# A change to a kernel

A Trainium2 kernel in raw Bass for eight cores. Each change is traced through the code before it is run; then its result is given, and at the end why.

## The inputs

From the reference program:

~~~python
D_MODEL = 1024
BATCH = 1
SEQ = 512
DEPTH = 1
CHUNK = 64
Q_BLOCK = 128
DSA_WIDTH = D_MODEL // 2
DSA_HEAD_DIM = 64
DSA_HEADS = DSA_WIDTH // DSA_HEAD_DIM
IDX_HEADS = 8
IDX_DIM = 64
TOPK_MAX = 256
HG_WIDTH = D_MODEL - DSA_WIDTH
HG_DK = 128
HG_HEADS = HG_WIDTH // HG_DK
HG_DV = HG_WIDTH // HG_HEADS
D_FF = ((8 * D_MODEL // 3 + 255) // 256) * 256
ALPHA = (2.0 * DEPTH) ** 0.25
BETA = (8.0 * DEPTH) ** -0.25
LN_EPS = 1e-5
RMS_EPS = 1e-6
SPLIT_SIZES = (DSA_WIDTH, DSA_WIDTH, DSA_WIDTH, IDX_HEADS * IDX_DIM, IDX_DIM, IDX_HEADS,
               HG_HEADS * HG_DK, HG_HEADS * HG_DK, HG_WIDTH, HG_WIDTH)
D_PROJ = sum(SPLIT_SIZES)
kernel_name = "hybrid_dsa_hgrn2_deepnorm_block"
_drawn_inputs = setup_inputs
def setup_inputs(seed: int = 0) -> dict:
    key = jax.random.key(seed)
    keys = jax.random.split(key, 16)
    f32 = jnp.float32
    x = jax.random.normal(keys[0], (BATCH, SEQ, D_MODEL), f32)
    col_scale = []
    for j, s in enumerate(SPLIT_SIZES):
        col_scale.append(jnp.full((s,), BETA if j in (2, 8) else 1.0, f32))
    col_scale = jnp.concatenate(col_scale)
    w_in = jax.random.normal(keys[1], (DEPTH, D_MODEL, D_PROJ), f32) * (D_MODEL ** -0.5) * col_scale
    w_out = jax.random.normal(keys[2], (DEPTH, D_MODEL, D_MODEL), f32) * (D_MODEL ** -0.5) * BETA
    hg_lb_logits = 0.1 * jax.random.normal(keys[3], (DEPTH + 1, HG_HEADS * HG_DK), f32)
    hg_norm_g = 1.0 + 0.02 * jax.random.normal(keys[4], (DEPTH, HG_WIDTH), f32)
    ln1_g = 1.0 + 0.02 * jax.random.normal(keys[5], (DEPTH, D_MODEL), f32)
    ln1_b = 0.02 * jax.random.normal(keys[6], (DEPTH, D_MODEL), f32)
    w_gate = jax.random.normal(keys[7], (DEPTH, D_MODEL, D_FF), f32) * (D_MODEL ** -0.5) * BETA
    w_up = jax.random.normal(keys[8], (DEPTH, D_MODEL, D_FF), f32) * (D_MODEL ** -0.5) * BETA
    w_down = jax.random.normal(keys[9], (DEPTH, D_FF, D_MODEL), f32) * (D_FF ** -0.5) * BETA
    ln2_g = 1.0 + 0.02 * jax.random.normal(keys[10], (DEPTH, D_MODEL), f32)
    ln2_b = 0.02 * jax.random.normal(keys[11], (DEPTH, D_MODEL), f32)
    return {"x": x, "w_in": w_in, "w_out": w_out, "hg_lb_logits": hg_lb_logits,
            "hg_norm_g": hg_norm_g, "ln1_g": ln1_g, "ln1_b": ln1_b, "w_gate": w_gate,
            "w_up": w_up, "w_down": w_down, "ln2_g": ln2_g, "ln2_b": ln2_b}
def setup_inputs(seed=0):
    import zlib
    import numpy as np
    out = dict(_drawn_inputs(seed))
    spreads = {}
    factors = {'hg_lb_logits': 3.249,
     'hg_norm_g': 8.0,
     'ln1_g': 2.694,
     'ln1_b': 2.732,
     'ln2_g': 2.921,
     'ln2_b': 2.83}
    for name, (base, spread) in spreads.items():
        noise = np.random.default_rng([zlib.crc32(name.encode()), seed]).standard_normal(out[name].shape)
        drawn = base * np.exp(spread * noise) if base else spread * noise
        out[name] = __import__('jax').numpy.asarray(drawn.astype(out[name].dtype))
    for name, factor in factors.items():
        out[name] = (out[name] * factor).astype(out[name].dtype)
    return out
~~~

## The kernel

This version passes the check below. Parts that the changes do not touch are left out, as marked.

~~~python
from contextlib import ExitStack
import concourse.bass as bass
from concourse import mybir
F32 = mybir.dt.float32
F32R = mybir.dt.float32r
I32 = mybir.dt.int32
ALU = mybir.AluOpType
ACT = mybir.ActivationFunctionType
CORES = 8
P = 128
SEQ, D = 512, 1024
OWN = SEQ // CORES
PRIOR = SEQ - OWN
TILES = SEQ // P
KT = D // P
# ... lines 16 to 19 left out
CH = 64
# ... lines 21 to 23 left out
ALPHA = 2.0 ** 0.25
# ... lines 25 to 39 left out
SLABS = ([("in", "ik", 2048, 72)]
# ... lines 41 to 48 left out
NS = len(SLABS)
NDOWN = FT // 2
SPLIT = [n for n, s in enumerate(SLABS) if s[0] in ("in", "x")]
OWN_SLABS = [n for n, s in enumerate(SLABS) if s[0] == "own"]
VALUE0 = SLABS.index(("value", 3144, 0))
# ... lines 54 to 67 stand in the diff
            FREED.append((X_PLACE, None))
        FREED.append(place)
for m in USED:
    free((FREED[m][0], m))
    if SLABS[m][:3] == ("in", "dk", 768):
        free(*[(RING, DECAYED), (RING + 1, SCORED)])
    if SLABS[m][:3] == ("in", "dv", 0):
# ... lines 75 to 87 stand in the diff
    return 16 * sum(1 for m in range(n + 1) if slot_of(m) == slot_of(n) and m != X1)
UNITS = [(k, u, SLABS[n][1]) for k, n in enumerate(SPLIT) for u in range(2 if SLABS[n][3] == 256 else 1)]
# ... lines 90 to 104 stand in the diff
def slab_arrays(w_in, w_out, w_gate, w_up, w_down):
    import numpy as np
    rows = {"in": w_in[0].reshape(KT, P, -1), "out": w_out[0].reshape(KT, P, -1), "gate": w_gate[0].reshape(KT, P, -1),
            "up": w_up[0].reshape(KT, P, -1), "down": w_down[0].reshape(FT, P, -1)}
    made = {"in": [], "ik": [], "out": [], "ffn": [], "down": []}
    def beside(a, b):
        return np.stack([a, b], axis=1).transpose(2, 0, 1, 3).reshape(P, -1)
    for s in SLABS:
        if s[1] == "dv":
            made["in"].append(rows["in"][4 * s[2]:4 * s[2] + 4, :, 1024:1536].transpose(1, 0, 2).reshape(P, -1))
        elif s[0] == "in":
            w = rows["in"][:, :, s[2]:s[2] + s[3]]
            w = w.transpose(1, 0, 2)
            made["ik" if s[1] == "ik" else "in"].append(w.reshape(P, -1))
        elif s[0] == "value":
            made["in"].append(rows["in"][4 * s[2]:4 * s[2] + 4, :, s[1]:s[1] + 512].transpose(1, 0, 2).reshape(P, -1))
        elif s[0] == "own":
            two = rows["in"][2 * s[2]:2 * s[2] + 2]
            made["in"].append(beside(*(two[:, :, c:c + 512] for c in OWN_COLUMNS[s[1]])))
        elif s[0] == "out":
            two = rows["out"][OUT_TILES[2 * s[1]:2 * s[1] + 2]]
            made["out"].append(beside(two[:, :, 0:512], two[:, :, 512:D]))
        elif s[0] == "ffn":
            (c, w), n = CHUNKS[s[1]], ffn_tiles(s[1])
            tiles = FFN_TILES[n * s[2]:n * s[2] + n]
            made["ffn"].append(beside(rows["gate"][tiles][:, :, c:c + w], rows["up"][tiles][:, :, c:c + w]))
        elif s[0] == "down":
            two = rows["down"][2 * s[1]:2 * s[1] + 2]
            made["down"].append(beside(two[:, :, 0:512], two[:, :, 512:D]))
    return {name: np.ascontiguousarray(np.stack(v)) for name, v in made.items()}
def array_of(n):
    def name(m):
        kind = SLABS[m][0]
        return "ik" if SLABS[m][1] == "ik" else "in" if kind in ("own", "value") else kind
    return name(n), sum(1 for m in range(n) if name(m) == name(n))
def build(nc, first, absent, columns, params, slabs, out):
    with ExitStack() as ctx:
        def sem(name):
            return ctx.enter_context(nc.semaphore(name))
        top = [SCRATCH + 128]
        def at(name, shape, dt, offset):
            return nc.alloc_sbuf_tensor_at(name, shape, dt, offset=offset)
        def keep(name, shape, dt=F32):
            size = 4
            for s in shape[1:]:
                size *= s
            t = at(name, shape, dt, top[0])
            top[0] += (size + 31) // 32 * 32
            assert top[0] <= 229344, (name, top[0])
            return t
        ctx.enter_context(nc.sbuf_tensor("arena", [P, 56500], F32))
        ident = keep("ident", [P, P])
# ... lines 157 to 159 left out
        gone = keep("gone", [P, SEQ])
# ... lines 161 to 181 left out
        xT_at = top[0]
        xT_hi = keep("xT_hi", [P, KT, SEQ], F32R)
        xT_lo = keep("xT_lo", [P, KT, SEQ], F32R)
        raw_at = top[0]
        ring = [keep(f"ring{i}", [P, 2048]) for i in range(RING)]
        ring_lo = [at(f"ring_lo{i}", [P, 2048], F32R, raw_at + 8192 * i) for i in range(RING)]
# ... lines 188 to 194 stand in the diff
        hf_hi = w_hi_flat.rearrange("p (k c) -> p k c", c=512)
        xo_at = top[0]
        xo = keep("xo", [P, KT, OWN])
        kk_at = top[0]
        kkT = keep("kkT", [P, HG, SEQ])
        G_at = top[0]
        GT = keep("GT", [P, HG, SEQ])
        yT_at = top[0]
        yT = keep("yT", [P, KT, HG * OWN])
        kT_at = top[0]
        kT = keep("kT", [P, PAIRS, SEQ])
        v_at = top[0]
        vN = keep("vN", [P, TILES, 512])
        bm_at = top[0]
# ... lines 209 to 220 left out
        AT_at = top[0]
        AT = keep("AT", [P, TILES, HG, OWN])
        AT_lo = at("AT_lo", [P, TILES, HG * OWN], F32R, AT_at)
        AT_hi = at("AT_hi", [P, TILES, HG * OWN], F32R, hq_at)
        o_rms = keep("o_rms", [P, 2])
        hgT = keep("hgT", [P, HG, OWN])
        aT = at("aT", [P, PAIRS, OWN], F32, own_q_at)
        first_raw = at("first_raw", [P, KT, 1024], F32, kk_at)
        hf_raw, x_raw = first_raw[:, :, 0:512], first_raw[:, :, 512:1024]
        hf_lo = at("hf_lo", [P, KT, 1024], F32R, kk_at)
# ... lines 231 to 237 stand in the diff
        pT = at("pT", [P, PAIRS, TILES, P], F32, xT_at)
        ik_lo = at("ik_lo", [P, SEQ], F32R, ik2_at)
        ik_hi = at("ik_hi", [P, SEQ], F32R, bm_at + 4096)
        iq_parts = at("iq_parts", [P, PAIRS, 2, OWN], F32R, bm_at + 6144)
        iq_hi = at("iq_hi", [P, PAIRS, OWN], F32R, score_at)
        own_n = at("own_n", [P, 512], F32, bm_at + 2048)
        x1 = at("x1", [P, 512], F32, ik2_at)
        o_n = at("o_n", [P, 2, P], F32, score_at)
# ... lines 246 to 263 stand in the diff
            sem(s) for s in ("const_step", "ident_ready", "ident_r_ready", "consts_ready"))
        xT_hi_done, xT_lo_done, xo_ready = (sem(s) for s in ("xT_hi_done", "xT_lo_done", "xo_ready"))
        xt_ps, xt_out = sem("xt_ps"), sem("xt_out")
        unit_done, dv_done, unit_out = sem("unit_done"), sem("dv_done"), sem("unit_out")
        own_copied, own_ps, own_out = sem("own_copied"), sem("own_ps"), sem("own_out")
        iw_ready, iw_summed, ik_ready = sem("iw_ready"), sem("iw_summed"), sem("ik_ready")
        ik_hi_done, ik_lo_done, iq_step = sem("ik_hi_done"), sem("ik_lo_done"), sem("iq_step")
        idx_done, rel_done, acc_done, acc_shifted = (sem(s) for s in ("idx_done", "rel_done", "acc_done", "acc_shifted"))
        topk_step, mask_ready, mask_spread, bias_ready = (
            sem(s) for s in ("topk_step", "mask_ready", "mask_spread", "bias_ready"))
        lb_step, lb_exp = sem("lb_step"), sem("lb_exp")
        f_done, kk_done, ln_done, G_done = sem("f_done"), sem("kk_done"), sem("ln_done"), sem("G_done")
        suffix, own_kept, R_done, R_exp, kd_mul = (sem(s) for s in ("suffix", "own_kept", "R_done", "R_exp", "kd_mul"))
        prior_ps, prior_out = sem("prior_ps"), sem("prior_out")
        lev_sub, lev_exp, lev_mul, lev_ps, A_step = (
            sem(s) for s in ("lev_sub", "lev_exp", "lev_mul", "lev_ps", "A_step"))
        qg_exp, qg_mul = sem("qg_exp"), sem("qg_mul")
        A_hi_done, A_lo_done = sem("A_hi_done"), sem("A_lo_done")
        sq_done, rms_root, rms_done, o_normed, o_turned = (
            sem(s) for s in ("sq_done", "rms_root", "rms_done", "o_normed", "o_turned"))
        ln_root = sem("ln_root")
        hg_scaled, r_step = sem("hg_scaled"), sem("r_step")
        qk_done, masked, exp_done, rinv_done, normed = (
            sem(s) for s in ("qk_done", "masked", "exp_done", "rinv_done", "normed"))
        pT_done, pT_dve, pT_out, pv_done, aT_out = sem("pT_done"), sem("pT_dve"), sem("pT_out"), sem("pv_done"), sem("aT_out")
        sums_open, seeded, sum_half, ln_step, ln_norm = (sem(s) for s in ("sums_open", "seeded", "sum_half", "ln_step", "ln_norm"))
        stats_done, stats_spread = sem("stats_done"), sem("stats_spread")
        x1T_ps, x1T_act, x1T_dve, x1_step = sem("x1T_ps"), sem("x1T_act"), sem("x1T_dve"), sem("x1_step")
        silu_done, h_done, hT_out = (sem(s) for s in ("silu_done", "h_done", "hT_out"))
        last_step, stored, end_loaded = sem("last_step"), sem("stored"), sem("end_loaded")
        block = ctx.enter_context(nc.Block())
        def raw(n):
            s = slot_of(n)
            return ring[s][:] if s < RING else more[s - RING][:]
        def low(n):
            return x_nat_lo[:] if n == X1 else ring_lo[slot_of(n)][:]
        def wait_slab(eng, n):
            eng.wait_ge(slab_loaded[slot_of(n)], loaded(n))
# ... lines 302 to 331 left out
        def _(sp):
            def load(n):
# ... lines 334 to 347 left out
                if n == NS - 1:
                    sp.dma_start(raw(n)[:, 0:size // 2], slabs[name][row][:, 0:size // 2]).then_inc(slab_loaded[slot_of(n)], 16)
                    sp.dma_start(raw(n)[:, size // 2:size], slabs[name][row][:, size // 2:size]).then_inc(end_loaded, 16)
                else:
                    sp.dma_start(raw(n)[:, 0:size], slabs[name][row]).then_inc(slab_loaded[slot_of(n)], 16)
            for i, (a, b) in enumerate(FIRST):
                rows = first[a * P:b * P, :].rearrange("(p r) c -> p r c", r=b - a)
                sp.dma_start(first_raw[:, a:b, :], rows).then_inc(first_loaded[i], 16)
            sp.dma_start(small_t[:], columns).then_inc(small_loaded, 16)
            for n in range(OWN_SLABS[KT // 2]):
                load(n)
            sp.dma_start(gone[0:OWN, :], absent.partition_broadcast(OWN).rearrange("p a s -> p (a s)")
                         ).then_inc(gone_loaded, 16)
            for n in range(OWN_SLABS[KT // 2], NS):
                if n != X1:
                    load(n)
            sp.wait_ge(last_step, 3)
            sp.dma_start(out[:, 0:256], x1[:, 0:256]).then_inc(stored, 16)
            sp.wait_ge(stored, 32)
        @block.tensor
        def _(pe):
            mm, turn = nc.tensor.matmul, nc.tensor.transpose
            def three(o, a_hi, a_lo, b_hi, b_lo, first, end):
                mm(o, a_hi, b_hi, start=first, stop=False)
                mm(o, a_hi, b_lo, start=False, stop=False)
                return mm(o, a_lo, b_hi, start=False, stop=end)
# ... lines 374 to 386 stand in the diff
                pe.wait_ge(lo_done, k + 1)
                if kind == "dk":
                    pe.wait_ge(hf_out, HG)
                if kind == "y" and j < OF_KIND["y"][2]:
# ... lines 391 to 394 left out
                if kind == "y":
                    pe.wait_ge(A_lo_done, 1)
                    for part in range(2):
                        for i in range(TILES):
                            c = slice(i * 512 + (2 * u + part) * P, i * 512 + (2 * u + part + 1) * P)
                            last = three(ps[:, unit_bank(j), 256 * part:256 * part + 256], hi[:, c], lo[:, c],
                                         AT_hi[:, i, :], AT_lo[:, i, :], i == 0, i == TILES - 1)
                elif kind == "ik":
                    for kt in range(KT):
                        both = ik_w[:, kt * P:(kt + 1) * P]
                        mm(ps[:, IK_BANK, :], both, xT_hi[:, kt, :], start=kt == 0, stop=False)
                        last = mm(ps[:, IK_BANK, :], both, xT_lo[:, kt, :], start=False, stop=kt == KT - 1)
                else:
                    for kt in tiles:
                        c = slice((2 * kt + u) * P, (2 * kt + u + 1) * P)
# ... lines 410 to 413 left out
            def value_products(kts):
                for kt in kts:
                    k = UNITS[OF_KIND["dv"][2 * (kt // 4)]][0]
                    pe.wait_ge(lo_done, k + 1)
                    c = slice(kt % 4 * 512, kt % 4 * 512 + 512)
                    for i in range(TILES):
# ... lines 420 to 428 left out
                        if kt == KT - 1 and i < TILES - 1:
# ... lines 430 to 449 left out
            def index_weights():
                wait_slab(pe, SPLIT[0])
                pe.wait_ge(xo_ready, 1)
                for kt in range(KT):
                    half = kt % 2
# ... lines 455 to 457 left out
            def beside(o_bank, n, cols, rows, first, end, fresh=()):
                wait_slab(pe, n)
                for kk, stationary in enumerate(rows):
                    if fresh and fresh[kk] % 4 < 2:
                        pe.wait_ge(x1T_act, (0, 1, 4, 5).index(fresh[kk]) + 1)
                    elif fresh:
                        pe.wait_ge(x1T_dve, (2, 3, 6, 7).index(fresh[kk]) + 1)
# ... lines 465 to 498 left out
            def index():
                pe.wait_ge(iq_step, 5)
                pe.wait_ge(ik_lo_done, 1)
                pe.wait_ge(iw_ready, 1)
                for g in range(PAIRS):
                    two = iq_parts[:, g, :, :]
                    mm(ps[:, 4 + g, :], two, ik_hi[:], start=True, stop=False)
                    mm(ps[:, 4 + g, :], two, ik_lo[:], start=False, stop=True).then_inc(idx_done, 1)
# ... lines 507 to 518 left out
            def levels():
# ... lines 520 to 524 left out
                for pair in range(NL // 2):
                    bank, c = level_home(2 * pair)
                    for h in range(HG):
                        for l in (2 * pair, 2 * pair + 1):
# ... lines 529 to 532 left out
                            last = mm(o, X, second, start=True, stop=True)
                last.then_inc(lev_ps, 1)
            def values():
# ... lines 536 to 538 left out
                for g in range(2):
                    for kt in range(KT):
                        if g == 0 and kt % 2 == 0:
                            pe.wait_ge(unit_out, OF_KIND["y"][kt // 2] + 1)
                        for h in (2 * g, 2 * g + 1):
                            b, c = OWN * (h % 2), kt % 4 * 512 + h * P
                            last = mm(ps[b:b + OWN, 6, g * P:(g + 1) * P], yT[:, kt, h * OWN:(h + 1) * OWN],
                                      raw(VALUE0 + kt // 4)[:, c:c + P], start=kt == 0, stop=kt == KT - 1)
                        if g == 1 and kt % 4 == 3:
                            last.then_inc(slab_used, 1)
            def turn_values():
                pe.wait_ge(o_normed, 2)
                for g in range(2):
                    last = turn(ps[:, 6, 256 + g * P:256 + (g + 1) * P], o_n[:, g, :], ident[:])
# ... lines 553 to 560 left out
            def turn_p(g):
                pe.wait_ge(normed, g + 1)
                for j in range(TILES):
                    last = turn(ps[:, 2 + g % 2, j * P:(j + 1) * P], probs[:, g, j * P:(j + 1) * P], ident[:])
                last.then_inc(pT_done, 1)
            def weighted_values(g):
# ... lines 567 to 570 left out
                bank = 4 if g < 2 else 7
                pe.wait_ge(masked, 1 if g < 2 else PAIRS)
                pe.wait_ge(unit_out, OF_KIND["dv"][3] + 1)
                for j in range(TILES):
                    for h in (2 * g, 2 * g + 1):
                        b, q = OWN * (h % 2), OWN * AT_HALF[h]
                        last = mm(ps[b:b + OWN, bank, (g % 2) * OWN:(g % 2 + 1) * OWN], vN[:, j, h * DH:(h + 1) * DH],
# ... lines 578 to 586 stand in the diff
                for part in range(2):
                    one = ident_r[:]
                    mm(ps[:, SUM_BANK[s][part], 0:256].rearrange("p (a b) -> p a b", b=P), one,
                       one.unsqueeze(1).broadcast_to([P, 2, P]), start=True, stop=False).then_inc(sums_open, 1)
            def sums(s, n, rows, end):
                wait_slab(pe, n)
                steps = [(part, kk) for part in range(2) for kk in range(len(rows))]
                if n == NS - 1:
                    steps = [(part, kk) for kk in range(len(rows)) for part in range(2)]
                for part, kk in steps:
                    if n == NS - 1 and (part, kk) == (0, 1):
                        pe.wait_ge(end_loaded, 16)
                    for half in range(2):
                        a = (2 * kk + half) * 512 + 256 * part
                        last = mm(ps[OWN * half:OWN * (half + 1), SUM_BANK[s][part], 0:256], rows[kk], raw(n)[:, a:a + 256],
                                  start=False, stop=end and kk == len(rows) - 1)
                    if end and part == 0 and kk == len(rows) - 1:
                        last.then_inc(sum_half, 1)
                last.then_inc(slab_used, 1)
            def mix(i):
                if i == 0:
                    pe.wait_ge(seeded, 1)
                    pe.wait_ge(masked, PAIRS)
                if i < 2:
                    pe.wait_ge(aT_out, i + 1)
                else:
# ... lines 613 to 623 stand in the diff
            own_products(0)
            turn_x((2, 3))
            unit(dk[0])
            own_turned(0)
            unit(dk[1])
            index()
# ... lines 630 to 644 left out
            open_sums(0)
            values()
            weighted_values(0)
            weighted_values(1)
            weighted_values(2)
            weighted_values(3)
            mix(0)
            turn_values()
# ... lines 653 to 678 stand in the diff
                pe.wait_ge(hT_out, 8 * ((2 * q + 1) // 4 + 1))
                sums(1, DOWN0 + q, [hT[:, f, :] for f in (2 * q, 2 * q + 1)], q == NDOWN - 1)
        @block.scalar
        def _(act):
            def cp(o, i, scale=1.0):
                return nc.scalar.activation(o, i, ACT.Copy, scale=scale)
            def split_hi(k):
                n = SPLIT[k]
                if n != X1:
                    wait_slab(act, n)
                if k >= 3:
                    wait_used(act, SPLIT[k - 2])
                elif k:
                    act.wait_ge(hf_done, HG)
                if SLABS[n][1] == "ik":
# ... lines 694 to 710 stand in the diff
                    cp(xT_hi[:, kt, :], x_raw[:, kt, :]).then_inc(xT_hi_done, 1)
# ... lines 712 to 717 stand in the diff
                if kind == "dv" and g < TILES - 1:
                    act.wait_ge(dv_done, g + 1)
                else:
                    act.wait_ge(unit_done, j + 1)
                src = ps[:, unit_bank(j), :]
                if kind == "ik":
                    cp(ik2[0:OWN, :], src[0:OWN, :])
                    cp(half_sum[0:OWN, :], src[OWN:P, :]).then_inc(unit_out, 1)
                elif kind == "dk":
                    cp(kT[:, g, :], src).then_inc(unit_out, 1)
                elif kind == "dv":
                    if g == 0:
                        act.wait_ge(mask_ready, 1)
                    cp(vN[:, g, :], src).then_inc(unit_out, 1)
                else:
                    cp(yT[:, 2 * g:2 * g + 2, :], src.rearrange("p (i f) -> p i f", i=2)).then_inc(unit_out, 1)
            def x_out(i):
                act.wait_ge(xt_ps, i + 1)
                cp(x_nat[:, 512 * i:512 * (i + 1)], ps[:, 6 + i % 2, :]).then_inc(xt_out, 1)
            def own_copy(p):
# ... lines 738 to 740 left out
                cp(own_n[:], ps[:, 2, :]).then_inc(own_copied, 1)
            def turned_of(which):
                return ps[:, 3, :].rearrange("p (g k q) -> p g k q", k=2, q=OWN)[:, :, which % 2, :]
            def to_heads(p, scale):
# ... lines 745 to 747 left out
                cp(own_q[:], turned_of(p), scale).then_inc(own_out, 1)
            def load_table(function):
                nc.scalar.activation(warm[:], eps_ln[:], function)
            def seed():
                act.wait_ge(sums_open, 4)
                act.wait_ge(x1_step, 2)
                for part in range(2):
                    last = cp(ps[:, SUM_BANK[1][part], 0:256], x1[:, 256 * part:256 * (part + 1)], ALPHA)
# ... lines 756 to 760 left out
            def turned_p(g):
                act.wait_ge(pT_done, g - 1)
                cp(pT[:, g, :, :].rearrange("p j q -> p (j q)"), ps[:, 2 + g % 2, :]).then_inc(pT_out, 1)
# ... lines 764 to 769 left out
            for half in range(2):
                for odd in range(2):
                    last = cp(iw_parts[OWN * half:OWN * (half + 1), odd, :],
                              ps[OWN * odd:OWN * (odd + 1), IW_BANK, half:8:2], IDX_SCALE)
# ... lines 774 to 776 left out
            cp(ik_hi[:], ik2[:]).then_inc(ik_hi_done, 1)
# ... lines 778 to 787 left out
            cp(hqT[:], turned_of(HQ)).then_inc(own_out, 1)
# ... lines 789 to 796 left out
            cp(half_sum[0:OWN, :], acc[OWN:P, :]).then_inc(acc_shifted, 1)
# ... lines 798 to 810 left out
            act.wait_ge(prior_ps, 1)
            cp(AT[:, 0:2, :, :].rearrange("p i h t -> p (i h t)"), ps[:, 4, :])
            cp(AT[:, 2, :, :].rearrange("p h t -> p (h t)"), ps[:, 5, 0:256])
            cp(AT[0:OWN, 3, :, :].rearrange("p h t -> p (h t)"), ps[0:OWN, 5, 256:512]).then_inc(prior_out, 1)
# ... lines 815 to 821 stand in the diff
            exps(1)
            exps(2)
            exps(3)
            split_hi(6)
            for i in range(TILES):
# ... lines 827 to 832 stand in the diff
            turned_p(3)
            wait_used(act, VALUE0 + 1)
            for g in range(2):
                last = nc.scalar.activation(o_sq[:, g, :], ps[:, 6, g * P:(g + 1) * P], ACT.Square,
# ... lines 837 to 840 left out
            for part in range(2):
                act.wait_ge(pv_done, 2 * part + 2)
                cp(aT[:, 2 * part:2 * part + 2, :].rearrange("p g q -> p (g q)"), ps[:, (4, 7)[part], 0:128]
                   ).then_inc(aT_out, 1)
            def root(s):
                act.wait_ge(ln_step, 2 * s + 1)
                nc.scalar.activation(rstd[:, s:s + 1], moments[:, s, 1:2], ACT.Sqrt, bias=eps_ln[:, 0:1]
                                     ).then_inc(ln_root, 1)
# ... lines 849 to 862 stand in the diff
                if c >= 2:
                    act.wait_ge(h_done, c - 1)
                nc.scalar.activation(silu_n[OWN:P, c % 2, 0:w], ps[0:OWN, c % 2, 0:w], ACT.Silu).then_inc(silu_done, 1)
            for c in range(len(CHUNKS)):
# ... lines 867 to 873 left out
            act.dma_start(out[:, 256:512], x1[:, 256:512]).then_inc(stored, 16)
        @block.vector
        def _(dve):
            V = nc.vector
            def split_lo(k):
                n = SPLIT[k]
                dve.wait_ge(hi_done, k + 1)
                if SLABS[n][1] == "ik":
                    hi, lo = ik_parts(ik_w[:])
                    V.tensor_tensor(lo, ik_raw(n), hi.bitcast(F32), ALU.subtract).then_inc(lo_done, 1)
                    return
                V.tensor_tensor(low(n), raw(n), w_hi[:, k % 2, :].bitcast(F32), ALU.subtract
# ... lines 886 to 888 left out
            V.tensor_copy(ident_r[:], ident[:]).then_inc(ident_r_ready, 1)
# ... lines 890 to 892 left out
            for i, (a, b) in enumerate(FIRST):
# ... lines 894 to 897 left out
                V.tensor_tensor(hf_lo[:, a:b, 0:512], hf_raw[:, a:b, :], hf_hi[:, a:b, :].bitcast(F32), ALU.subtract
                                ).then_inc(first_lo, 1)
                for kt in range(a, b):
                    wait_x_hi(dve, kt)
                    V.tensor_tensor(xT_lo[:, kt, :], x_raw[:, kt, :], xT_hi[:, kt, :].bitcast(F32), ALU.subtract
                                    ).then_inc(xT_lo_done, 1)
            split_lo(0)
            dve.wait_ge(small_loaded, 16)
            V.tensor_tensor(lb_m[:], lb_l[:, 0, :], lb_l[:, 1, :], ALU.max).then_inc(lb_step, 1)
            dve.wait_ge(lb_step, 1)
            V.tensor_tensor(lb_e[:], lb_l, lb_m[:].unsqueeze(1).broadcast_to([P, 2, HG]), ALU.subtract).then_inc(lb_step, 1)
            dve.wait_ge(lb_exp, 1)
            V.tensor_tensor(lb_m[:], lb_e[:, 0, :], lb_e[:, 1, :], ALU.add).then_inc(lb_step, 1)
# ... lines 911 to 915 left out
            V.tensor_scalar(one_lb[:], lb[:], -1.0, 1.0, ALU.mult, ALU.add).then_inc(lb_step, 1)
            dve.wait_ge(unit_out, OF_KIND["ik"][0] + 1)
            V.tensor_tensor(ik2[OWN:P, :], ik2[0:OWN, :], half_sum[0:OWN, :], ALU.add).then_inc(ik_ready, 1)
            dve.wait_ge(ik_ready, 1)
            V.tensor_tensor(ik2[0:OWN, :], ik2[0:OWN, :], half_sum[0:OWN, :], ALU.add).then_inc(ik_ready, 1)
            split_lo(1)
            dve.wait_ge(ik_hi_done, 1)
            V.tensor_tensor(ik_lo[:], ik2[:], ik_hi[:].bitcast(F32), ALU.subtract).then_inc(ik_lo_done, 1)
            G4 = GT[:].rearrange("p h (c t) -> p h c t", t=CH)
            for h in range(HG):
                dve.wait_ge(ln_done, h + 1)
                dve.wait_ge(consts_ready, 1)
                V.tensor_tensor_scan(out=GT[:, h, :], data0=keep_state[:], data1=GT[:, h, :], initial=0.0,
                                     op0=ALU.mult, op1=ALU.add).then_inc(G_done, 1)
# ... lines 930 to 933 left out
            for t, c in enumerate(reversed(range(PRIOR_CHUNKS))):
                if t == 0:
                    ins = V.tensor_copy(chunk_sum[:, :, c], G4[:, :, c, CH - 1])
                else:
                    dve.wait_ge(suffix, t)
                    ins = V.tensor_tensor(chunk_sum[:, :, c], chunk_sum[:, :, c + 1], G4[:, :, c, CH - 1], ALU.add)
                ins.then_inc(suffix, 1)
# ... lines 941 to 944 left out
            for odd in range(2):
                rows = slice(OWN * odd, OWN * (odd + 1))
                V.tensor_copy(iq_parts[0:OWN, :, odd, :], iq_hi[rows, :, :]).then_inc(iq_step, 1)
# ... lines 948 to 951 left out
            V.tensor_tensor(iw2[:], iw_parts[:, 0, :], iw_parts[:, 1, :], ALU.add).then_inc(iw_summed, 1)
            dve.wait_ge(iw_summed, 1)
            for g in range(PAIRS):
                dve.wait_ge(rel_done, g + 1)
                if g == 0:
                    ins = V.tensor_scalar(acc[:], rel[:, 0, :], iw2[:, 0:1], None, ALU.mult)
                else:
                    dve.wait_ge(acc_done, g)
                    ins = V.scalar_tensor_tensor(out=acc[:], in0=rel[:, g % 2, :], scalar=iw2[:, g:g + 1], in1=acc[:],
                                                 op0=ALU.mult, op1=ALU.add)
                ins.then_inc(acc_done, 1)
            dve.wait_ge(acc_shifted, 1)
            dve.wait_ge(consts_ready, 1)
            V.tensor_tensor(score[0:OWN, :], acc[0:OWN, :], half_sum[0:OWN, :], ALU.add).then_inc(topk_step, 1)
            dve.wait_ge(topk_step, 1)
            dve.wait_ge(gone_loaded, 16)
            V.scalar_tensor_tensor(out=score[0:OWN, :], in0=gone[0:OWN, :], scalar=NEG, in1=score[0:OWN, :],
                                   op0=ALU.mult, op1=ALU.add).then_inc(topk_step, 1)
            dve.wait_ge(topk_step, 2)
            V.tensor_scalar(gone[0:OWN, :], gone[0:OWN, :], FAR, None, ALU.mult).then_inc(mask_ready, 1)
            def spread_levels():
# ... lines 973 to 976 left out
                for l, m in enumerate(LEVELS):
                    bank, c = level_home(l)
                    rows = slice(OWN * (l % 2), OWN * (l % 2) + OWN)
# ... lines 980 to 1011 left out
            V.tensor_tensor(gone[0:OWN, :], score[0:OWN, :], gone[0:OWN, :], ALU.add).then_inc(mask_ready, 1)
            split_lo(5)
            dve.wait_ge(mask_spread, 1)
            for g in range(PAIRS):
                V.scalar_tensor_tensor(out=probs[:, g, :], in0=dist[:], scalar=neg_slope[:, g:g + 1], in1=gone[:],
                                       op0=ALU.mult, op1=ALU.add).then_inc(bias_ready, 1)
            for g in range(PAIRS):
                dve.wait_ge(qk_done, g // 2 + 1)
                dve.wait_ge(bias_ready, 2 + g)
                V.tensor_tensor_reduce(out=probs[:, g, :], in0=ps[:, 4 + g, :], in1=probs[:, g, :], scale=-1.0,
                                       scalar=3.0e38, op0=ALU.add, op1=ALU.min, accum_out=nmax[:, g:g + 1]
# ... lines 1023 to 1029 left out
            for g in range(2):
                dve.wait_ge(normed, g + 1)
                for h in range(4):
                    rows = probs[32 * h:32 * (h + 1), g, :].rearrange("p (j q r) -> p q j r", q=4, r=32)
                    for q in range(4):
                        V.transpose(pT[32 * q:32 * (q + 1), g, :, 32 * h:32 * (h + 1)], rows[:, q, :, :]).then_inc(pT_dve, 1)
            dve.wait_ge(sums_open, 2)
            for part in range(2):
                ins = V.tensor_scalar(ps[:, SUM_BANK[0][part], 0:256], x1[:, 256 * part:256 * (part + 1)], ALPHA, None, ALU.mult)
            ins.then_inc(seeded, 1)
# ... lines 1040 to 1049 left out
            def moments_of(s):
                for half in range(2):
                    if half:
# ... lines 1053 to 1055 left out
                    V.bn_stats(out=stats[:, s, half, :], in_=ps[:, SUM_BANK[s][half], 0:256]).then_inc(stats_done, 1)
                dve.wait_ge(stats_done, 2 * s + 2)
                V.tensor_copy(stats[OWN:P, s, 2:4, :], stats[0:OWN, s, 0:2, :]).then_inc(stats_spread, 1)
                dve.wait_ge(stats_spread, 2 * s + 2)
                V.bn_aggr(out=moments[:, s, :], in_=stats[:, s, :, :]).then_inc(ln_step, 1)
            def scale_of(s):
# ... lines 1062 to 1067 stand in the diff
                half = a // 256
                V.tensor_scalar(x1n[:, a:b], ps[:, SUM_BANK[0][half], a % 256:a % 256 + b - a], moments[:, 0, 0:1],
                                rstd[:, 0:1], ALU.subtract, ALU.mult).then_inc(ln_norm, 1)
            for kt in (2, 3, 6, 7):
                k = kt % 4
                dve.wait_ge(x1T_ps, k + 1)
                V.tensor_scalar(x1T[:, kt, :], ps[:, X1T_BANK[k], OWN * (kt // 4):OWN * (kt // 4 + 1)], g1_t[:, kt:kt + 1],
                                b1_t[:, kt:kt + 1], ALU.mult, ALU.add).then_inc(x1T_dve, 1)
# ... lines 1076 to 1088 left out
            dve.wait_ge(par_ready, 1)
            dve.wait_ge(ln_step, 3)
            def centred(half):
                cols = slice(256 * half, 256 * (half + 1))
                V.scalar_tensor_tensor(out=x1[:, cols], in0=ps[:, SUM_BANK[1][half], 0:256], scalar=moments[:, 1, 0:1],
                                       in1=g2[:, cols], op0=ALU.subtract, op1=ALU.mult).then_inc(last_step, 1)
# ... lines 1095 to 1097 left out
            for half in range(2):
                cols = slice(256 * half, 256 * (half + 1))
                dve.wait_ge(last_step, 1 + half)
                V.scalar_tensor_tensor(out=x1[:, cols], in0=x1[:, cols], scalar=rstd[:, 1:2], in1=b2[:, cols],
                                       op0=ALU.mult, op1=ALU.add).then_inc(last_step, 1)
        @block.gpsimd
        def _(pool):
            g = nc.gpsimd
            n = [0]
            def then(ins):
                n[0] += 1
                ins.then_inc(const_step, 1)
                pool.wait_ge(const_step, n[0])
            then(g.memset(ident[:], 0.0))
# ... lines 1112 to 1131 left out
            g.tensor_tensor(dist[:], dist[:], score[:], ALU.add).then_inc(consts_ready, 1)
            pool.wait_ge(lb_step, 6)
            for h in range(HG):
                pool.wait_ge(hf_out, h + 1)
                g.tensor_scalar(GT[:, h, :], kkT[:, h, :], one_lb[:, h:h + 1], lb[:, h:h + 1], ALU.mult, ALU.add
                                ).then_inc(f_done, 1)
                pool.wait_ge(f_done, h + 1)
                g.tensor_scalar(kkT[:, h, :], GT[:, h, :], -1.0, 1.0, ALU.mult, ALU.add).then_inc(kk_done, 1)
# ... lines 1140 to 1142 left out
            for h in range(HG):
                g.tensor_tensor(G4[:, h, 0:PRIOR_CHUNKS, :],
                                chunk_sum[:, h, :].unsqueeze(2).broadcast_to([P, PRIOR_CHUNKS, CH]),
                                G4[:, h, 0:PRIOR_CHUNKS, :], ALU.subtract).then_inc(R_done, 1)
            pool.wait_ge(lo_done, 4)
            for l, m in enumerate(LEVELS):
                G1, G2 = blocks(G_own[:], m)
                e1, e2 = blocks(E[:, l, :, :], m)
                ref = G1[:, :, m - 1:m].broadcast_to([P, HG * CH // (2 * m), m])
                g.tensor_tensor(e1, ref, G1, ALU.subtract).then_inc(lev_sub, 1)
                g.tensor_tensor(e2, G2, ref, ALU.subtract).then_inc(lev_sub, 1)
# ... lines 1154 to 1165 left out
            pool.wait_ge(small_loaded, 16)
# ... lines 1167 to 1169 left out
            pool.wait_ge(par_ready, 1)
            pool.wait_ge(ln_norm, len(NORM_PIECES))
            g.tensor_tensor(x1[:], x1n[:], g1, ALU.mult).then_inc(x1_step, 1)
            pool.wait_ge(x1_step, 1)
            g.tensor_tensor(x1[:], x1[:], b1, ALU.add).then_inc(x1_step, 1)
def kernel(x, w_in, w_out, hg_lb_logits, hg_norm_g, ln1_g, ln1_b, w_gate, w_up, w_down, ln2_g, ln2_b):
    import numpy as np
    from concourse import bacc
    from concourse.bass_utils import run_bass_kernel_spmd
# ... lines 1179 to 1185 stand in the diff
    for c in range(CORES):
        empty = PRIOR - OWN * c
        context = np.concatenate([np.zeros((empty, D), tokens.dtype), tokens[0:OWN * (c + 1)]], axis=0)
        absent = np.zeros((1, SEQ), np.float32)
        absent[0, 0:empty] = 1.0
        both = np.concatenate([hf, context.reshape(SEQ, KT, P).transpose(2, 1, 0)], axis=2)
        first = np.concatenate([both[:, a:b].reshape(-1, 1024) for a, b in FIRST], axis=0)
        halves = context.reshape(TILES, P, 2, 512).transpose(2, 1, 0, 3).reshape(2, P, TILES * 512)
        cores.append({"in_w_x": np.ascontiguousarray(halves[0:1]), "in_first": first, "in_absent": absent, **shared})
    nc = bacc.Bacc("TRN2", target_bir_lowering=False, num_devices=1, dynamic_dma_scratch_size=SCRATCH)
    given = {k: nc.dram_tensor(k, v.shape, mybir.dt.from_np(v.dtype), kind="ExternalInput").ap()
             for k, v in cores[0].items()}
    out = nc.dram_tensor("out_y", (P, 512), F32, kind="ExternalOutput").ap()
    build(nc, *(given[f"in_{k}"] for k in ("first", "absent", "columns", "params")),
          {k[5:]: v for k, v in given.items() if k.startswith("in_w_")}, out)
    results = run_bass_kernel_spmd(nc, cores, core_ids=list(range(CORES))).results
    return np.concatenate([np.concatenate([r["out_y"][0:OWN], r["out_y"][OWN:P]], axis=1) for r in results], axis=0)[None]
~~~

## The check

Each version is built for the chip and then run in the instruction-level simulator with its race detector on. The run must end, and the outputs must be finite and agree with the reference within bounds. A version can fail by a data race, a semaphore race, a deadlock, NaN or inf, wrong values, a read of memory that it has not written, or a refusal by the build. The simulator fills memory that was never written with NaN and refuses most reads of bytes that still belong to an earlier tile.

## Change 1, to the kernel above

~~~diff
--- before.py
+++ after.py
@@ -54,14 +54,14 @@
 OUT0 = SLABS.index(("out", 0))
 DOWN0 = SLABS.index(("down", 0))
 FFN_SLABS = [[n for n, s in enumerate(SLABS) if s[:2] == ("ffn", c)] for c in range(len(CHUNKS))]
-RING = 11
+RING = 12
 SCRATCH = 1024
 DECAYED, SCORED, LOGITS, TURNED = "decayed", "scored", "logits", "turned"
 DK1 = SLABS.index(("in", "dk", 768, 256))
 USED = [n for n in range(OWN_SLABS[-1] + 1) if n != DK1] + [DK1] + list(range(OWN_SLABS[-1] + 1, NS))
 FREED = [(s, None) for s in range(RING)]
 X1 = SLABS.index(("x", "y", 1, 256))
-X_PLACE = RING + 10
+X_PLACE = RING + 9
 def free(*places):
     for place in places:
         if len(FREED) == X1:
@@ -75,13 +75,11 @@
         free((RING + 2, LOGITS))
     if SLABS[m][:3] == ("in", "dv", 1):
         free(*[(RING + 3 + i, m) for i in range(3)])
-    if SLABS[m][:3] == ("x", "y", 0):
-        free((RING + 9, m))
     if SLABS[m][:3] == ("x", "y", 1):
         free((RING + 6, m))
     if m == VALUE0 + 1:
         free(*[(RING + 7, m), (RING + 8, TURNED)])
-PLACES = RING + 11
+PLACES = RING + 10
 def slot_of(n):
     return FREED[n][0]
 def loaded(n):
@@ -90,15 +88,15 @@
 OF_KIND = {kind: [j for j, v in enumerate(UNITS) if v[2] == kind] for _, _, kind in UNITS}
 NU = len(UNITS)
 IK_BANK, IW_BANK = 4, 5
-ROWS_BANK = 4
-WARM = 5
+LOW_ROWS = 32
+ROWS_HOME = ([(6, 0, 0, 512)], [(2, 256, 0, 256), (3, 256, 256, 512)], [(0, 0, 0, 512)], [(5, 0, 0, 512)])
 DV_BANK = (1, 2, 3, 0)
 Y_BANK = (4, 7, 4, 7)
-SUM_BANK = ((5, 1), (5, 6))
+SUM_BANK = ((5, 1), (2, 3))
 FIRST = [(0, 1), (1, 2), (2, 3), (3, 4), (4, 6), (6, 8)]
 X_BY_DVE = 4
 PIECE_OF = [i for i, (a, b) in enumerate(FIRST) for _ in range(a, b)]
-X1T_BANK = (7, 4, 2, 3)
+X1T_BANK = (7, 4, 7, 4)
 NORM_PIECES = ((0, 128), (128, 256), (256, 512))
 AT_BANK = [2 * (h // 4) + h % 2 for h in range(HEADS)]
 AT_HALF = [(0, 1, 1, 0)[h % 4] for h in range(HEADS)]
@@ -188,7 +186,6 @@
         x_nat_at = top[0]
         x_nat = keep("x_nat", [P, 2048])
         x_nat_lo = at("x_nat_lo", [P, 2048], F32R, x_nat_at)
-        norms = keep("norms", [P, 4, 512])
         w_hi_at = top[0]
         w_hi = keep("w_hi", [P, 2, 2048], F32R)
         w_hi_flat = w_hi[:].rearrange("p k c -> p (k c)")
@@ -231,7 +228,9 @@
         keep_state = at("keep_state", [P, SEQ], F32, bm_at)
         rel = at("rel", [P, 2, SEQ], F32, v_at)
         acc = at("acc", [P, SEQ], F32, v_at + 4096)
-        rows_in = at("rows_in", [8, 512], F32, v_at + 4096)
+        rows_in = gone[0:LOW_ROWS + 8, :]
+        row_parts = at("row_parts", [LOW_ROWS + 8, 512], F32R, AT_at)
+        row_of = at("row_of", [LOW_ROWS + 8, 8, OWN], F32R, AT_at + 2048)
         half_sum = at("half_sum", [P, SEQ], F32, v_at + 6144)
         ik_w = at("ik_w", [P, KT * P], F32R, v_at)
         E = at("E", [P, NL, HG, OWN], F32, yT_at)
@@ -246,18 +245,19 @@
         o_sq = at("o_sq", [P, 2, P], F32, score_at + 1024)
         x1n = at("x1n", [P, 512], F32, hq_at)
         x1T = at("x1T", [P, KT, OWN], F32, xo_at)
+        norms = at("norms", [P, 4, 512], F32, w_hi_at + 8192)
         g1, b1, g2, b2 = (norms[:, i, :] for i in range(4))
         silu_n = at("silu_n", [P, 2, 512], F32, v_at)
         h_n = at("h_n", [P, 2, 512], F32, v_at + 4096)
         hT = at("hT", [P, FT, OWN], F32, xT_at)
         more = [at(f"more{i}", [P, 2048], F32, offset) for i, offset in enumerate(
-            [G_at, kk_at, kT_at] + [xT_at + 8192 * i for i in range(1, 4)] + [w_hi_at, yT_at, bm_at, w_hi_at + 8192])] + [x_nat]
+            [G_at, kk_at, kT_at] + [xT_at + 8192 * i for i in range(1, 4)] + [w_hi_at, yT_at, bm_at])] + [x_nat]
         ps = ctx.enter_context(nc.psum_tensor("ps", [P, 8, 512], F32))
         slab_loaded = [sem(f"slab_loaded{s}") for s in range(PLACES)]
         first_loaded = [sem(f"first_loaded{i}") for i in range(len(FIRST))]
         first_hi, first_lo, x_hi_dve = sem("first_hi"), sem("first_lo"), sem("x_hi_dve")
-        small_loaded, gone_loaded, par_loaded, rows_spread, par_ready = (
-            sem(s) for s in ("small_loaded", "gone_loaded", "par_loaded", "rows_spread", "par_ready"))
+        small_loaded, gone_loaded, par_loaded, rows_hi, rows_ready, rows_spread, par_ready = (
+            sem(s) for s in ("small_loaded", "gone_loaded", "par_loaded", "rows_hi", "rows_ready", "rows_spread", "par_ready"))
         hf_done, hf_out, iw_done = sem("hf_done"), sem("hf_out"), sem("iw_done")
         hi_done, lo_done, slab_used = sem("hi_done"), sem("lo_done"), sem("slab_used")
         const_step, ident_ready, ident_r_ready, consts_ready = (
@@ -374,13 +374,14 @@
             def keep_warm(count):
                 for _ in range(count):
                     mm(ps[:, 3, 0:P], ident[:], ident[:], start=True, stop=True)
-            def spread_rows():
-                pe.wait_ge(par_loaded, 16)
-                for n in range(4):
-                    for half in range(2):
-                        r = 2 * n + half
-                        last = mm(ps[OWN * half:OWN * (half + 1), ROWS_BANK + n, :], ident[0:8, r:r + 1].broadcast_to([8, OWN]),
-                                  rows_in[:], start=True, stop=True)
+            def spread_rows(which):
+                pe.wait_ge(rows_ready, 2)
+                for n in which:
+                    if n == 3:
+                        pe.wait_ge(ln_norm, len(NORM_PIECES))
+                    one = row_of[:, 2 * n:2 * n + 2, :].rearrange("p r t -> p (r t)")
+                    for bank, c, a, b in ROWS_HOME[n]:
+                        last = mm(ps[:, bank, c:c + b - a], one, row_parts[:, a:b], start=True, stop=True)
                     last.then_inc(rows_spread, 1)
             def unit(j, tiles=range(KT)):
                 k, u, kind = UNITS[j]
@@ -578,9 +579,7 @@
                                   pT[:, AT_BANK[h], j, q:q + OWN], start=(j == 0), stop=(j == TILES - 1))
                 last.then_inc(pv_done, 1)
             def open_sums(s):
-                if s:
-                    pe.wait_ge(ln_norm, len(NORM_PIECES))
-                else:
+                if s == 0:
                     pe.wait_ge(ident_r_ready, 1)
                     pe.wait_ge(masked, PAIRS)
                     pe.wait_ge(unit_out, OF_KIND["y"][2] + 1)
@@ -613,11 +612,9 @@
                     pe.wait_ge(r_step, 1)
                 sums(0, OUT0 + i, [(aT if i < 2 else hgT)[:, kt % 4, :] for kt in OUT_TILES[2 * i:2 * i + 2]], i == KT // 2 - 1)
             pe.wait_ge(ident_ready, 1)
-            keep_warm(WARM)
-            spread_rows()
+            keep_warm(11)
             dk, y = (OF_KIND[kind] for kind in ("dk", "y"))
             first_units()
-            pe.wait_ge(par_ready, 1)
             unit(OF_KIND["ik"][0])
             index_weights()
             turn_x((0, 1))
@@ -653,26 +650,29 @@
             mix(1)
             mix(2)
             mix(3)
-            keep_warm(7)
+            spread_rows((0, 1, 2))
+            keep_warm(2)
+            open_sums(1)
             def turn_x1(blocks_of):
                 for k in blocks_of:
                     pe.wait_ge(ln_norm, min(k, 2) + 1)
+                    if k >= 2:
+                        pe.wait_ge(x1T_act, 4)
                     turn(ps[:, X1T_BANK[k], 0:P], x1n[:, k * P:(k + 1) * P], ident[:]).then_inc(x1T_ps, 1)
             turn_x1((0, 1))
+            spread_rows((3,))
             def ffn(c):
                 if c >= 2:
                     pe.wait_ge(h_done, c - 1)
                 n, slabs_of = ffn_tiles(c), FFN_SLABS[c]
                 for i, m in enumerate(slabs_of):
                     tiles = FFN_TILES[n * i:n * i + n]
-                    if c == 0 and i == len(slabs_of) // 2:
+                    if c == 0 and i == 1:
                         turn_x1((2, 3))
                     beside(c % 2, m, CHUNKS[c][1], [x1T[:, kt, :] for kt in tiles], i == 0, i == len(slabs_of) - 1,
                            tiles if c == 0 else ())
             for c in range(len(CHUNKS)):
                 ffn(c)
-                if c == 0:
-                    open_sums(1)
             for q in range(NDOWN):
                 if q == 0:
                     pe.wait_ge(seeded, 2)
@@ -694,17 +694,8 @@
                     ins = cp(ik_parts(ik_w[:])[0], ik_raw(n))
                 else:
                     ins = cp(w_hi[:, k % 2, :], raw(n))
-                if SLABS[n][0] == "x":
-                    half = SLABS[n][2]
-                    ins = cp(x1[OWN * half:OWN * (half + 1), :], raw(n)[OWN:P, (TILES - 1) * 512:TILES * 512])
                 ins.then_inc(hi_done, 1)
-            act.dma_start(rows_in[:], params).then_inc(par_loaded, 16)
             for i, (a, b) in enumerate(FIRST):
-                if i == 4:
-                    for n in range(4):
-                        act.wait_ge(rows_spread, n + 1)
-                        last = cp(norms[:, n, :], ps[:, ROWS_BANK + n, :])
-                    last.then_inc(par_ready, 1)
                 act.wait_ge(first_loaded[i], 16)
                 cp(hf_hi[:, a:b, :], hf_raw[:, a:b, :]).then_inc(first_hi, 1)
                 for kt in range(max(a, X_BY_DVE), b):
@@ -712,6 +703,16 @@
             split_hi(0)
             act.wait_ge(lb_step, 2)
             nc.scalar.activation(lb_e[:], lb_e[:], ACT.Exp).then_inc(lb_exp, 1)
+            def own_rows(half):
+                n = SLABS.index(("x", "y", half, 256))
+                if n != X1:
+                    wait_slab(act, n)
+                cp(x1[OWN * half:OWN * (half + 1), :], raw(n)[OWN:P, (TILES - 1) * 512:TILES * 512])
+            def rows_out(n):
+                act.wait_ge(rows_spread, n + 1)
+                for bank, c, a, b in ROWS_HOME[n]:
+                    last = cp(norms[:, n, a:b], ps[:, bank, c:c + b - a])
+                return last
             def out_of(j):
                 k, u, kind = UNITS[j]
                 g = OF_KIND[kind].index(j)
@@ -815,7 +816,9 @@
             act.wait_ge(prior_out, 1)
             act.wait_ge(A_step, 1 + NL)
             cp(AT_hi[:], AT[:].rearrange("p i h t -> p i (h t)")).then_inc(A_hi_done, 1)
+            own_rows(0)
             split_hi(5)
+            own_rows(1)
             act.wait_ge(mask_ready, 2)
             cp(gone[OWN:P, :], gone[0:OWN, :]).then_inc(mask_spread, 1)
             exps(0)
@@ -827,6 +830,7 @@
                 out_of(dv[i])
             out_of(y[0])
             load_table(ACT.Sqrt)
+            act.dma_start(rows_in, params).then_inc(par_loaded, 16)
             for i in range(1, 4):
                 out_of(y[i])
             turned_p(2)
@@ -849,14 +853,20 @@
             def spread_stats(s):
                 act.wait_ge(stats_done, 2 * s + 2)
                 cp(stats[0:OWN, s, 2:4, :], stats[OWN:P, s, 0:2, :]).then_inc(stats_spread, 1)
+            act.wait_ge(par_loaded, 16)
+            cp(row_parts[:], rows_in).then_inc(rows_hi, 1)
             spread_stats(0)
             root(0)
+            rows_out(2)
             for kt in (0, 1, 4, 5):
                 k = kt % 4
                 act.wait_ge(x1T_ps, k + 1)
                 nc.scalar.activation(x1T[:, kt, :], ps[:, X1T_BANK[k], OWN * (kt // 4):OWN * (kt // 4 + 1)], ACT.Identity,
                                      scale=g1_t[:, kt:kt + 1], bias=b1_t[:, kt:kt + 1]).then_inc(x1T_act, 1)
             load_table(ACT.Silu)
+            for n in (0, 1, 3):
+                last = rows_out(n)
+            last.then_inc(par_ready, 1)
             def silu(c):
                 w = CHUNKS[c][1]
                 wait_used(act, FFN_SLABS[c][-1])
@@ -1062,6 +1072,13 @@
                 dve.wait_ge(ln_root, s + 1)
                 V.reciprocal(rstd[:, s:s + 1], rstd[:, s:s + 1]).then_inc(ln_step, 1)
                 dve.wait_ge(ln_step, 2 * s + 2)
+            V.tensor_tensor(row_of[:], ident[0:LOW_ROWS + 8, 0:8].unsqueeze(2).broadcast_to([LOW_ROWS + 8, 8, OWN]),
+                            ident[0:LOW_ROWS + 8, LOW_ROWS:LOW_ROWS + 8].unsqueeze(2).broadcast_to([LOW_ROWS + 8, 8, OWN]),
+                            ALU.add).then_inc(rows_ready, 1)
+            dve.wait_ge(rows_hi, 1)
+            low_rows = slice(LOW_ROWS, LOW_ROWS + 8)
+            V.tensor_tensor(row_parts[low_rows, :], rows_in[low_rows, :], row_parts[low_rows, :].bitcast(F32), ALU.subtract
+                            ).then_inc(rows_ready, 1)
             moments_of(0)
             scale_of(0)
             for a, b in NORM_PIECES:
@@ -1179,7 +1196,10 @@
     shared = {f"in_w_{k}": v for k, v in slab_arrays(*map(np.asarray, (w_in, w_out, w_gate, w_up, w_down))).items()}
     shared["in_columns"] = np.ascontiguousarray(np.concatenate(
         [np.asarray(v).reshape(-1, P) for v in (hg_lb_logits, hg_norm_g, ln1_g, ln1_b)], axis=0).T)
-    shared["in_params"] = np.concatenate([np.asarray(v).reshape(2, 512) for v in (ln1_g, ln1_b, ln2_g, ln2_b)], axis=0)
+    rows = np.concatenate([np.asarray(v).reshape(2, 512) for v in (ln1_g, ln1_b, ln2_g, ln2_b)], axis=0)
+    shared["in_params"] = np.zeros((LOW_ROWS + 8, 512), rows.dtype)
+    for a in (0, LOW_ROWS):
+        shared["in_params"][a:a + 8] = rows
     cores = []
     tokens = np.asarray(x)[0]
     hf = np.asarray(w_in)[0][:, 2632:3144].reshape(KT, P, 512).transpose(1, 0, 2)
~~~

### Trace

1. The hunks, in order.
   - RING goes 11→12, X_PLACE is RING+9, the RING+9 free is dropped, and PLACES is RING+10.
   - ROWS_BANK and WARM give way to LOW_ROWS=32 and ROWS_HOME. SUM_BANK[1] becomes (2,3) and X1T_BANK becomes (7,4,7,4).
   - `norms` leaves `keep` and aliases w_hi_at+8192. `rows_in` becomes gone[0:40]. `row_parts` and `row_of` alias AT.
   - `more` loses w_hi_at+8192. The semaphores rows_hi and rows_ready are new.
   - TensorE: spread_rows is rewritten, open_sums(1) moves, turn_x1 gains a wait, and warmups change.
   - ScalarE: own_rows, rows_out, a later params DMA, and the rows_hi copy.
   - VectorE: row_of and the row_parts low half. Host: params is [40,512].

2. Space. `norms` gave up 4*512*4 = 8192 bytes per partition, and the ring gains one [P,2048] F32, also 8192. The top is unchanged, so the 229344 assert holds as before. `row_parts` takes 2048 bytes at AT_at and `row_of` 8*64*4 = 2048 at AT_at+2048. AT is 4*4*64*4 = 4096 bytes, so both fit.

3. Places. `more` now has 3+3+3 = 9 entries plus x_nat = 10, indices RING+0 to RING+9. X_PLACE = RING+9 = 21 = x_nat, and PLACES = 22. Is any place handed out twice or missing? RING+6 (w_hi_at) is freed after x y 1, RING+7 and +8 after VALUE0+1. The freed total was 11 ring + 11 others; it is now 12+10, so the count is the same. FREED starts one longer, which covers the dropped free. Closed.

4. Does w_hi_at+8192 still have a user when `norms` is written? w_hi is [P,2,2048], so its second half is k%2==1. `raw` for RING+6 covers w_hi_at to +8192 only. The first rows_out comes after root(0), whose statistics follow mix(3) and hence all units: TensorE, in order, has read w_hi in unit y. VectorE's split_lo(5) read w_hi half 1 before the softmax. The aliases hf_hi of w_hi were read by first_units. Closed.

5. `rows_in` in `gone`. The DMA is issued by ScalarE after out_of(y[0]) and load_table, and writes gone[0:40]. The last readers of `gone` before the DMA are the bias loop on VectorE, `in1=gone[:]`, four bias_ready increments, and the copy to gone[OWN:P]. Does out_of(y[0]) imply the bias ops are done? exps(3) precedes it on ScalarE, and exps needs `masked`, whose tensor_tensor_reduce waits bias_ready>=2+g: g=3 gives 5. If mask_ready's counterpart adds one increment in an omitted line, 5 covers all the bias ops; printed lines show four, and 2+g up to 5 already ran in the passing kernel, so an unseen one exists. exps' waits are in left-out lines, but it reads probs after masking. Data order is VectorE bias → masked → exps(3) → DMA. Closed as far as printed.

6. `row_parts` and `row_of` in AT. AT's readers are the AT_hi copy and an AT_lo subtraction; AT_lo aliases AT and is read by TensorE in unit y. `row_of` is written by VectorE just before moments_of(0), after the transposes, seed and left-out lines. Does anything order it behind unit y's reads? The seed on VectorE waits `sums_open, 2`; open_sums(0) waits `unit_out, OF_KIND["y"][2]+1`, and that only proves unit y[2]'s evacuation. Is y[3]'s matmul complete? TensorE issues y[3] before open_sums(0), matmuls complete in program order, and sums_open is raised by a later matmul. Its completion implies y[3]'s reads. Closed.
   - The rows_hi copy by ScalarE to row_parts: it follows out_of(y[3]), which waits unit_done of y[3], so its reads are over. Closed.

7. ident for row_of. `ident[0:40, 0:8]` has ones at (p,p) for p<8. `ident[0:40, 32:40]` has ones at (32+r, r). The sum is one at p=r and p=32+r, both inputs starting at partition 0. Output [40,8,64] F32R. The stationary operand for n is row_of[:, 2n:2n+2] flattened to [40,128]; columns 0-63 pick row 2n, columns 64-127 row 2n+1. This equals the old halves. K=40, M=128, N≤512 are legal.

8. Contents of partitions 8-31. Host params is zeros with rows at 0:8 and 32:40, DMA [40,512] into [40,512], so all 40 partitions are written. row_parts is copied over all 40, and rows 32-39 are then replaced by rows_in − hi. Does the hi at 32-39 equal that at 0-7? The same values rounded the same way, yes. So the product is hi+lo, times 1. Precision holds. The subtraction reads and writes row_parts in place at the same start, partition 32, with 8 partitions; inputs in the same quadrant. rows_hi gates it. rows_ready: both increments are VectorE, and `wait_ge(rows_ready, 2)` needs both. Closed.

9. ROWS_HOME banks. After mix(3), spread_rows((0,1,2)) writes bank 6 (n=0), banks 2 and 3 columns 256-511 (n=1), bank 0 (n=2). rows_spread is raised once per n in TensorE order.
   - Bank 6: values and turned values were there; their readers (ScalarE Square, hgT scaling) finished before r_step, awaited in mix for i≥2. VectorE's own reads of bank 6 for o_n are before o_normed. Closed.
   - Banks 2, 3: turn_p outputs, read by turned_p before pT_out; weighted_values needs them. keep_warm(2) writes bank 3, columns 0-127, after n=1's columns 256-511. keep_warm uses start=True, which clears bits but not data, so n=1's data survives. Does anything read bank 3 at that time? rows_out(1) waits `rows_spread, 2`, which fires before keep_warm and open_sums(1) write banks 2 and 3. This is a possible same-bank conflict.

10. Test it. ScalarE's sequence is: rows_hi copy, spread_stats(0), root(0), rows_out(2), four x1T activations, table, then rows_out(0), (1), (3). rows_out(2) waits `rows_spread, 3` and reads bank 0. rows_out(1) follows x1T kt=5, which waits `x1T_ps, 2`; turn_x1((0,1)) is after keep_warm and open_sums(1) on TensorE. So TensorE has finished them. Then who writes banks 2 and 3 later? seed() copies into banks 2/3 columns 0-255 on ScalarE itself, and sums(1) comes after seeded. Columns 256-511 keep their data. Closed.

11. Bank 0: ffn(0) writes bank 0 in `beside(c % 2...)`. rows_out(2) must be done first. The first beside with fresh waits `x1T_act` 1, raised by ScalarE after rows_out(2) in its order. FFN_TILES could begin with a DVE-made tile: fresh[kk]%4≥2 waits x1T_dve, but those need turn_x1((2,3)), issued at i==1, so the first slab has only kt in 0,1,4,5. Closed. Bank 1 for ffn(1) holds SUM_BANK[0][1], whose normalisation reads end before ln_norm 3, awaited by spread_rows((3,)).

12. Bank 5: n=3 waits `ln_norm` = 3, so VectorE has finished with bank 5. spread 4 is read by ScalarE. SUM_BANK[1] no longer uses 5. Closed.

13. X1T_BANK (7,4,7,4): k=2,3 reuse banks 7 and 4 columns 0-127 after `x1T_act, 4`, so ScalarE's reads of k=0,1 are done. turn_x1((2,3)) at i==1 waits act 4, and act needs only x1T_ps 2. No cycle. Bank 7/4 held aT output, read before aT_out, awaited by mix(1).

14. Deadlock check: spread_rows (0,1,2) waits rows_ready 2, which needs the rows_hi copy after aT_out on ScalarE, no TensorE step beyond mix. `row_of` on VectorE precedes moments_of(0). rows_hi is ahead of spread_stats. No cycle. seed() waits `sums_open, 4` and x1_step 2, which needs par_ready, after spread_rows((3,)) and rows_out(3). spread_rows((3,)) precedes ffn. Fine. Does silu_n or another ScalarE step sit between? par_ready is raised before silu.

15. own_rows. x1 aliases ik2_at; ik_lo does too. The old copy was in split_hi. own_rows(0) comes before split_hi(5) and reads raw of x y 0, own_rows(1) reads raw(X1)=x_nat. Is x y 0's slot still unreleased? SPLIT[4] is apparently "x" y 0 and the release is unit_done by unit y, later on TensorE. But does the split produce lo in place: `low(n)` = ring_lo of the same slot, written by split_lo(4) on VectorE: `V.tensor_tensor(low(n), raw(n), w_hi...)`. own_rows(0) reads raw(n) after hi_done 5 has been raised, so split_lo(4) may overwrite raw with lo. The old copy came before hi_done's increment.

16. Which SPLIT index is it? "split_hi(5)" and split_hi(6) surround; own_rows(1) follows split_hi(5). If split_hi(6) is the last slab and y has halves 0 and 1, x y 0 is k=5 and y 1 is k=6. Then own_rows(0) precedes split_hi(5), before hi_done 6, and own_rows(1) precedes split_hi(6). UNITS agree: y has four units over two slabs, dk two, ik one, dv two slabs; ik, dk 512, dk 768, dv 0, dv 1, y 0, y 1 gives 7 entries, k=0..6. So both read before their hi_done. own_rows(0) waits its slab, and X1 is x_nat, written by ScalarE's x_out. A ScalarE read of its own earlier x_out has at least A-level waits between, and split_hi(6) had the same reach. x1 over ik2: ik_lo was consumed by index() on TensorE, and ik2 before it by the ik_hi copy and the ik_lo subtraction, long before the A_step waited here. Closed.

17. The riskiest new accesses are rows_out(1) against keep_warm and open_sums(1) in banks 2 and 3, closed by `act.wait_ge(x1T_ps, k + 1)`, and `row_parts` over AT_lo, closed by TensorE order under unit_done. Residual risk lies in left-out lines for exps and wait_used. A pass is forecast.

Verdict before the run: it passes the check (chance of passing: 77 in 100).

### Result

The version passed the check. It also gave the right result on a Trainium2 chip.

## Why change 1 passed

A near version failed with a data race:

~~~text
PsumBankConflict: PSUM bank conflict (core 0): PE WRITE(ps) and the earlier Activation READ(ps) both use PSUM bank 7, partitions 0-31, and nothing orders them: the earlier instruction is Activation instruction #95 and engine PE is only synchronized with Activation instructions through #91.
Prior Instruction I-1507 : ACT Activation out=[dt.float32@norms_143_set+768:[[2048, 128], [1, 256]]] in=[dt.float32@ps_set+3840:[[4096, 128], [1, 256]], 0, 1, 0] func=ActivationFunctionType.Copy 
[cut]
~~~

From that version to this one:

~~~diff
--- before.py
+++ after.py
@@ -90,5 +90,5 @@
 IK_BANK, IW_BANK = 4, 5
 LOW_ROWS = 32
-ROWS_HOME = ([(6, 0, 0, 512)], [(4, 256, 0, 256), (7, 256, 256, 512)], [(2, 256, 0, 256), (3, 256, 256, 512)], [(0, 0, 0, 512)])
+ROWS_HOME = ([(6, 0, 0, 512)], [(2, 256, 0, 256), (3, 256, 256, 512)], [(0, 0, 0, 512)], [(5, 0, 0, 512)])
 DV_BANK = (1, 2, 3, 0)
 Y_BANK = (4, 7, 4, 7)
@@ -375,7 +375,9 @@
                 for _ in range(count):
                     mm(ps[:, 3, 0:P], ident[:], ident[:], start=True, stop=True)
-            def spread_rows():
+            def spread_rows(which):
                 pe.wait_ge(rows_ready, 2)
-                for n in range(4):
+                for n in which:
+                    if n == 3:
+                        pe.wait_ge(ln_norm, len(NORM_PIECES))
                     one = row_of[:, 2 * n:2 * n + 2, :].rearrange("p r t -> p (r t)")
                     for bank, c, a, b in ROWS_HOME[n]:
@@ -649,5 +651,5 @@
             mix(2)
             mix(3)
-            spread_rows()
+            spread_rows((0, 1, 2))
             keep_warm(2)
             open_sums(1)
@@ -659,4 +661,5 @@
                     turn(ps[:, X1T_BANK[k], 0:P], x1n[:, k * P:(k + 1) * P], ident[:]).then_inc(x1T_ps, 1)
             turn_x1((0, 1))
+            spread_rows((3,))
             def ffn(c):
                 if c >= 2:
@@ -855,5 +858,5 @@
             spread_stats(0)
             root(0)
-            rows_out(3)
+            rows_out(2)
             for kt in (0, 1, 4, 5):
                 k = kt % 4
@@ -862,5 +865,5 @@
                                      scale=g1_t[:, kt:kt + 1], bias=b1_t[:, kt:kt + 1]).then_inc(x1T_act, 1)
             load_table(ACT.Silu)
-            for n in range(3):
+            for n in (0, 1, 3):
                 last = rows_out(n)
             last.then_inc(par_ready, 1)
~~~

The tightest place is a late ScalarE read of a spread row beside TensorE's reuse of that bank. `turn_x1((2, 3))` writes banks 7 and 4, and the only ScalarE count it waits for is `pe.wait_ge(x1T_act, 4)`. In the near version row pair 1 lived in banks 4 and 7, and `rows_out(1)` ran after the four x1T activations. The message fits: `norms_143_set+768` is 512+256, `ps_set+3840` is 7*512+256. From the fourth activation, #91, the table load, `rows_out(0)` and two pieces of `rows_out(1)` reach #95. The message does not name the PE write, but the turn of k = 2 is the only write to bank 7 in the printed lines that follows that wait.

Here `ROWS_HOME` puts pair 1 in banks 2 and 3. `keep_warm(2)` and `open_sums(1)` write there before the turns whose `x1T_ps` counts ScalarE awaits ahead of `rows_out(1)`. The first TensorE writer after that late read, `sums(1, ...)`, waits `seeded` 2. `seed()` needs `x1_step` 2, which needs `par_ready`, raised after the last late row read. Pair 2 in bank 0 is read by `rows_out(2)` before x1T activation 1, for which the first `ffn` slab waits. Pair 3 uses bank 5 after `ln_norm` 3.

The deciding rule is in the message and the Trainium skill's "PSUM — Partial Sum Buffer": two engines on one bank and quadrant need ordering, even at disjoint columns.

The trace in hindsight. The forecast was right. Steps 10 and 13 decided it: the late reads of banks 2 and 3 end before `seeded`, and banks 7 and 4 are reused only after `x1T_act` 4, when no row pair lives there. Step 15 is false: "own_rows(0) reads raw(n) after hi_done 5 has been raised" suggests its slab's split came first, and "SPLIT[4] is apparently" names the wrong entry. That slab is k=5, its increment is hi_done 6, and `own_rows(0)` precedes it; step 16 corrects this. Steps 5, 6, 9 and 11 rest partly on left-out lines: the fifth `bias_ready` increment, the place of y[3] on TensorE, readers of bank 6, and the order in `FFN_TILES`. The pass settles these for the checker; the correct chip run is separate evidence.

To carry over. When rows are parked in PSUM and copied out late, list the next TensorE writer of each bank and check that the semaphore count it waits for is raised after that copy, not merely after an earlier read of the same bank.
